# A change to a kernel

A Trainium2 kernel in Tile. Each change is traced through the code before it is run; then its result is given, and at the end why.

## The inputs

From the reference program:

~~~python
D_MODEL = 1024
BATCH = 1
SEQ = 512
DEPTH = 2
N_EVEN = (DEPTH + 1) // 2
N_ODD = DEPTH // 2
D_A = D_MODEL // 2
D_B = D_MODEL // 2
CONV_A = 31
CONV_B = 3
D_IN_EVEN = 2 * D_A + 3 * D_B
D_RNN = D_MODEL
RNN_BLOCK = 256
RNN_HEADS = D_RNN // RNN_BLOCK
CONV_C = 4
LRU_C = 8.0
N_EXPERTS = 16
N_EXPERT_GROUPS = 4
EXPERTS_PER_GROUP = N_EXPERTS // N_EXPERT_GROUPS
TOP_K = 2
D_EXPERT = D_MODEL
MOE_BLOCK = 128
LN_EPS = 1e-5
ALPHA = (2.0 * DEPTH) ** 0.25
BETA = (8.0 * DEPTH) ** -0.25
kernel_name = "hybrid_conformer_shortconv_rglru_grouped_moe_deepnorm"
_drawn_inputs = setup_inputs
def setup_inputs(seed: int = 0) -> dict:
    key = jax.random.key(seed)
    ks = jax.random.split(key, 26)
    nrm = lambda k, shape, s: jax.random.normal(k, shape, jnp.float32) * s
    a0 = jax.random.uniform(ks[19], (N_ODD, D_RNN), jnp.float32, 0.9, 0.999)
    s0 = a0 ** (1.0 / LRU_C)
    lam = jnp.log(s0) - jnp.log1p(-s0)
    return {
        "x": nrm(ks[0], (BATCH, SEQ, D_MODEL), 1.0),
        "ln1_g": 1.0 + nrm(ks[1], (DEPTH, D_MODEL), 0.02),
        "ln1_b": nrm(ks[2], (DEPTH, D_MODEL), 0.02),
        "ln2_g": 1.0 + nrm(ks[3], (DEPTH, D_MODEL), 0.02),
        "ln2_b": nrm(ks[4], (DEPTH, D_MODEL), 0.02),
        "even_w_in": nrm(ks[5], (N_EVEN, D_MODEL, D_IN_EVEN), D_MODEL ** -0.5),
        "even_a_dw": nrm(ks[6], (N_EVEN, CONV_A, D_A), CONV_A ** -0.5),
        "even_a_dw_b": nrm(ks[7], (N_EVEN, D_A), 0.02),
        "even_a_ln_g": 1.0 + nrm(ks[8], (N_EVEN, D_A), 0.02),
        "even_a_ln_b": nrm(ks[9], (N_EVEN, D_A), 0.02),
        "even_b_dw": nrm(ks[10], (N_EVEN, CONV_B, D_B), CONV_B ** -0.5),
        "even_w_out": nrm(ks[11], (N_EVEN, D_A + D_B, D_MODEL), BETA * (D_A + D_B) ** -0.5),
        "odd_w_in": nrm(ks[12], (N_ODD, D_MODEL, 2 * D_RNN), D_MODEL ** -0.5),
        "odd_c_dw": nrm(ks[13], (N_ODD, CONV_C, D_RNN), CONV_C ** -0.5),
        "odd_c_dw_b": nrm(ks[14], (N_ODD, D_RNN), 0.02),
        "odd_w_gate_a": nrm(ks[15], (N_ODD, RNN_HEADS, RNN_BLOCK, RNN_BLOCK), RNN_BLOCK ** -0.5),
        "odd_b_gate_a": nrm(ks[16], (N_ODD, RNN_HEADS, RNN_BLOCK), 0.02),
        "odd_w_gate_x": nrm(ks[17], (N_ODD, RNN_HEADS, RNN_BLOCK, RNN_BLOCK), RNN_BLOCK ** -0.5),
        "odd_b_gate_x": nrm(ks[18], (N_ODD, RNN_HEADS, RNN_BLOCK), 0.02),
        "odd_lam": lam,
        "odd_w_out": nrm(ks[20], (N_ODD, D_RNN, D_MODEL), BETA * D_RNN ** -0.5),
        "w_router": nrm(ks[21], (D_MODEL, N_EXPERTS), D_MODEL ** -0.5),
        "b_router": nrm(ks[22], (N_EXPERTS,), 0.01),
        "moe_w1": nrm(ks[23], (DEPTH, N_EXPERTS, D_MODEL, D_EXPERT), D_MODEL ** -0.5),
        "moe_w3": nrm(ks[24], (DEPTH, N_EXPERTS, D_MODEL, D_EXPERT), D_MODEL ** -0.5),
        "moe_w2": nrm(ks[25], (DEPTH, N_EXPERTS, D_EXPERT, D_MODEL), BETA * D_EXPERT ** -0.5),
    }
def setup_inputs(seed=0):
    import zlib
    import numpy as np
    out = dict(_drawn_inputs(seed))
    spreads = {}
    factors = {'even_a_ln_g': 3.03, 'even_a_ln_b': 4.335, 'odd_b_gate_a': 32.962, 'odd_b_gate_x': 8.0}
    for name, (base, spread) in spreads.items():
        noise = np.random.default_rng([zlib.crc32(name.encode()), seed]).standard_normal(out[name].shape)
        drawn = base * np.exp(spread * noise) if base else spread * noise
        out[name] = __import__('jax').numpy.asarray(drawn.astype(out[name].dtype))
    for name, factor in factors.items():
        out[name] = (out[name] * factor).astype(out[name].dtype)
    return out
~~~

## The kernel

This version passes the check below. Parts that the changes do not touch are left out, as marked.

~~~python
import math
from collections import deque
from contextlib import ExitStack
import concourse.bass as bass
import concourse.tile as tile
from concourse import mybir
from concourse.bass import ds
from concourse.masks import make_identity
from concourse._compat import with_exitstack
F32 = mybir.dt.float32
F32R = mybir.dt.float32r
BF = mybir.dt.bfloat16
I32 = mybir.dt.int32
AF = mybir.ActivationFunctionType
OP = mybir.AluOpType
AX = mybir.AxisListType
P = 128
T = 512
NT = T // P
D = 1024
KD = D // P
HALF = 512
E = 16
NG = 4
EPG = E // NG
EPS = 1e-5
ALPHA = 4.0 ** 0.25
LRU_C = 8.0
NV = 42
NW = 12
def pt(ap, p=P):
    return ap.rearrange("(k p) n -> p k n", p=p)
class Stream:
    def __init__(self, k, cap):
        self.k, self.cap = k, cap
        self.queue, self.live, self.ready = deque(), deque(), deque()
        self.lead = 0
        self.low(k.nc.vector)
    def plan(self, n, src):
        self.queue.append((n, src))
    def plan_cols(self, w, c):
        self.plan(KD, pt(w)[:, :, c * P:(c + 1) * P])
    def plan_rows(self, w, k):
        self.plan(1, pt(w)[:, k:k + 1])
    def plan_expert(self, w1, w3, w2):
        for h in range(2):
            for k in range(0, KD, 2):
                for w in (w1, w3):
                    self.plan(2, pt(w)[:, k:k + 2, h * HALF:(h + 1) * HALF])
        for k in range(KD):
            self.plan_rows(w2, k)
    def pump(self, cap=None):
        while self.queue and len(self.live) < (self.cap if cap is None else cap):
            n, src = self.queue.popleft()
            raw = self.k.V([P, n, D // n], F32, "raw")
            self.k.nc.sync.dma_start(raw, src)
            self.live.append((n, raw))
    def split(self):
        if not self.live:
            self.pump(1)
        n, raw = self.live.popleft()
        wh = self.k.V([P, n, D // n], F32R, "wh")
        wl = self.k.V([P, n, D // n], F32R, "wl")
        self.k.nc.scalar.activation(wh, raw, AF.Copy)
        self.lo[0].tensor_tensor(wl, raw, wh.bitcast(F32), op=OP.subtract)
        self.lo.rotate(-1)
        self.pump()
        return wh, wl
    def low(self, *engines):
        self.lo = deque(engines)
    def get(self):
        w = self.ready.popleft() if self.ready else self.split()
        self.ahead()
        return w
    def ahead(self):
        while len(self.ready) < self.lead and (self.live or self.queue):
            self.ready.append(self.split())
class Trunk:
    def __init__(self, ctx, tc, I, out, dbg=None):
        self.tc, self.nc, self.I, self.out = tc, tc.nc, I, out
        self.dbg = dbg or {}
        self.cp = ctx.enter_context(tc.tile_pool(name="consts", bufs=1))
        self.vp = ctx.enter_context(tc.tile_pool(name="vp", bufs=NV))
        self.wp = ctx.enter_context(tc.tile_pool(name="wp", bufs=NW))
        self.sp = ctx.enter_context(tc.tile_pool(name="small", bufs=3))
        self.pp = ctx.enter_context(tc.tile_pool(name="psum", bufs=8, space=bass.MemoryType.PSUM))
        self.n = 0
        self.kept = None
        self.ws = Stream(self, 4)
    def nm(self, s):
        self.n += 1
        return f"{s}{self.n}"
    def take(self, pool, shape, dt, s, tag):
        if self.kept is None:
            return pool.tile(list(shape), dt, name=self.nm(s), tag=tag)
        key = (tag, s, tuple(shape))
        if key not in self.kept:
            self.kept[key] = pool.tile(list(shape), dt, name=self.nm(s), tag=tag)
        return self.kept[key]
    def V(self, shape, dt=F32, s="v"):
        return self.take(self.vp, shape, dt, s, "v")
    def W(self, shape, dt=F32, s="w"):
        return self.take(self.wp, shape, dt, s, "w")
    def bank(self, shape=(P, HALF), s="b"):
        return self.take(self.pp, shape, F32, s, "b")
    def C(self, shape, dt=F32, s="c"):
        n = self.nm(s)
        return self.cp.tile(shape, dt, name=n, tag=n)
    def S(self, shape, dt=F32, s="s", bufs=3):
        return self.sp.tile(shape, dt, name=self.nm(s), tag=s, bufs=bufs)
    def hilo(self, hi, lo, src, act=True):
        if act:
            self.nc.scalar.activation(hi, src, AF.Copy)
        else:
            self.nc.vector.tensor_copy(hi, src)
        self.nc.vector.tensor_tensor(lo, src, hi.bitcast(F32), op=OP.subtract)
    def identity(self):
        self.ident = self.C([P, P])
        make_identity(self.nc, self.ident)
        t = self.C([P, 1])
        self.nc.scalar.activation(t, self.ident[:, 0:1], AF.Sigmoid)
    def consts(self):
        nc = self.nc
        self.identr = self.C([P, P], F32R)
        nc.vector.tensor_copy(self.identr, self.ident)
        self.ones = self.C([P, P], BF)
        nc.vector.memset(self.ones, 1.0)
        self.tri = self.C([P, P], BF)
        nc.gpsimd.affine_select(out=self.tri, in_=self.ones, pattern=[[1, P]], compare_op=OP.is_gt,
                                fill=0.0, base=0, channel_multiplier=-1)
        it = self.C([P, P], F32)
        nc.gpsimd.iota(it, pattern=[[1, P]], base=0, channel_multiplier=0,
                       allow_small_or_imprecise_dtypes=True)
        self.iota = self.C([P, P], BF)
        nc.vector.tensor_scalar(self.iota, it, 1.0, None, op0=OP.add)
        ip = self.C([P, 1], F32)
        nc.gpsimd.iota(ip, pattern=[[0, 1]], base=0, channel_multiplier=1,
                       allow_small_or_imprecise_dtypes=True)
        self.dum = self.C([P, 2], F32)
        nc.vector.tensor_scalar(self.dum[:, 0:1], ip, float(T), None, op0=OP.add)
        nc.vector.tensor_scalar(self.dum[:, 1:2], self.dum[:, 0:1], -1.0, None, op0=OP.mult)
        self.desc = self.C([P, E], F32)
        nc.vector.tensor_scalar(self.desc, it[:, 0:E], -1.0, float(E), op0=OP.mult, op1=OP.add)
        self.aux = self.C([P, NT, E, 6], BF)
        for t in range(NT):
            nc.gpsimd.memset(self.aux[:, t, :, 0:1], float(t * P))
        nc.vector.tensor_copy(self.aux[:, :, :, 1:2].rearrange("p t e o -> p (t e o)"),
                              ip[:, 0:1].broadcast_to([P, NT * E]))
        nc.gpsimd.memset(self.aux[:, :, :, 2:3], 1.0)
        self.mhalf = self.C([P, 8], F32)
        nc.vector.memset(self.mhalf, -0.5)
        self.wr = self.C([P, KD, E], F32)
        nc.scalar.dma_start(self.wr, pt(self.I["w_router"]))
        self.br = self.C([1, E], F32)
        br = self.I["b_router"]
        nc.scalar.dma_start(self.br, bass.AP(tensor=br.tensor, offset=br.offset, ap=[[0, 1], [1, E]]))
        self.one = self.C([1, P], F32)
        nc.vector.memset(self.one, 1.0)
    def param_rows(self, rows, width, q):
        src = self.V([P, 1024], F32, "prow")
        self.nc.vector.memset(src[:, 0:width], 0.0)
        o = 0
        for r in rows:
            q.dma_start(src[o:o + r.shape[0], 0:width], r)
            o += r.shape[0]
        return src, width, o
    def channel_params(self, src, width, n, res):
        nc = self.nc
        for c0 in range(0, width // P, 4):
            ps = self.bank([P, 4, P], "pp")
            for c in range(4):
                nc.tensor.transpose(ps[:, c], src[:, (c0 + c) * P:(c0 + c + 1) * P], self.ident)
            nc.vector.tensor_copy(res[:, c0:c0 + 4, :], ps[:, :, 0:n])
    def bcast_rows(self, vec, s):
        t = self.V([P, D], F32, s)
        self.nc.scalar.dma_start(t, bass.AP(tensor=vec.tensor, offset=vec.offset, ap=[[0, P], [1, D]]))
        return t
    def stats(self, parts):
        st = self.S([P, 2, 6], F32, "bst")
        for h, q in enumerate(parts):
            self.nc.vector.bn_stats(st[:, h], q)
        return self.moments(st[:, 0:len(parts)])
    def moments(self, st):
        nc = self.nc
        mv = self.S([P, 5], F32, "mv", bufs=4)
        nc.vector.bn_aggr(mv[:, 0:2], st)
        nc.vector.tensor_scalar(mv[:, 2:3], mv[:, 1:2], EPS, None, op0=OP.add)
        nc.gpsimd.tensor_tensor(mv[:, 3:4], mv[:, 2:3], self.mhalf[:, 0:1], op=OP.pow)
        return mv
    def halves(self, z, n=HALF):
        return [z[:, h * n:(h + 1) * n] for h in range(2)]
    def turn_half(self, xs):
        res = []
        for b in range(KD // 2):
            ps = self.bank([P, 2, 2 * P], "xp")
            for j in range(2):
                for t, x in enumerate(xs):
                    self.nc.tensor.transpose(ps[:, j, t * P:(t + 1) * P],
                                             x[:, (2 * b + j) * P:(2 * b + j + 1) * P], self.ident)
            res.append(ps)
        return res
    def scaled(self, ps, b, gb, on_act):
        nc = self.nc
        v = self.W([P, 2, 2 * P], F32, "xv")
        for j in range(2):
            g = gb[:, 2 * b + j]
            if on_act:
                nc.scalar.activation(v[:, j], ps[:, j], AF.Identity, bias=g[:, 1:2], scale=g[:, 0:1])
            else:
                nc.vector.tensor_scalar(v[:, j], ps[:, j], g[:, 0:1], g[:, 1:2], op0=OP.mult, op1=OP.add)
        return v
    def split_half(self, xT, src, b, half):
        c = slice(half * 2 * P, (half + 1) * 2 * P)
        if b not in xT:
            xT[b] = [self.V([P, 2, T], F32R, "xT") for _ in range(2)]
        hi, lo = xT[b]
        self.hilo(hi[:, :, c], lo[:, :, c], src)
    def pairs_in(self, xT):
        return [(xT[k // 2][0][:, k % 2], xT[k // 2][1][:, k % 2]) for k in range(KD)]
    def mm3(self, ps, pairs):
        nc = self.nc
        n = len(pairs)
        for i, ((ah, al), (bh, bl)) in enumerate(pairs):
            nc.tensor.matmul(ps, ah, bh, start=(i == 0), stop=False)
            nc.tensor.matmul(ps, ah, bl, start=False, stop=False)
        for i, ((ah, al), (bh, bl)) in enumerate(pairs):
            nc.tensor.matmul(ps, al, bh, start=False, stop=(i == n - 1))
    def project_in(self, xT, w):
        wh, wl = w
        ps = self.bank()
        self.mm3(ps, [((wh[:, k], wl[:, k]), xT[k]) for k in range(KD)])
        return ps
    def out_begin(self, korder):
        self.wo, self.wo_left, self.po = {}, list(korder), {}
    def out_weights(self, n):
        for _ in range(min(n, len(self.wo_left))):
            self.wo[self.wo_left.pop(0)] = self.ws.get()
    def out_part(self, t, ks, mix, first, last):
        nc = self.nc
        if first:
            self.po[t] = [self.bank(), self.bank()]
        for i, k in enumerate(ks):
            while k not in self.wo:
                self.out_weights(1)
            mh, ml = mix(k, t)
            wh, wl = self.wo[k]
            for a, w in ((mh, wh), (ml, wh), (mh, wl)):
                for h in range(2):
                    nc.tensor.matmul(self.po[t][h], a, w[:, 0, h * HALF:(h + 1) * HALF],
                                     start=(first and i == 0 and a is mh and w is wh),
                                     stop=(last and i == len(ks) - 1 and w is wl))
    def out_finish(self, t, x, g, b):
        v = self.nc.vector
        z = self.V([P, D], F32, "z")
        zh = self.halves(z)
        st = self.S([P, 2, 6], F32, "bst")
        for h, ps in enumerate(self.po.pop(t)):
            v.scalar_tensor_tensor(zh[h], self.halves(x)[h], ALPHA, ps, op0=OP.mult, op1=OP.add)
            v.bn_stats(st[:, h], zh[h])
        mv = self.moments(st)
        for q, gh, bh in zip(zh, self.halves(g), self.halves(b)):
            v.scalar_tensor_tensor(q, q, mv[:, 0:1], gh, op0=OP.subtract, op1=OP.mult)
            v.scalar_tensor_tensor(q, q, mv[:, 3:4], bh, op0=OP.mult, op1=OP.add)
        return z
    def plan_even(self):
        self.order0 = []
        for i in range(4):
            self.order0 += [i, 4 + i]
        for i in range(4):
            self.order0 += [12 + i, 16 + i, 8 + i]
        ks = self.korder(0)
        for idx, c in enumerate(self.order0):
            self.ws.plan_cols(self.I["even_w_in"][0], c)
            if idx >= 12:
                self.ws.plan_rows(self.I["even_w_out"][0], ks.pop(0))
    def korder(self, layer):
        return list(range(KD)) if layer else [4, 5, 6, 7, 0, 1, 2, 3]
    def conv_mixer(self, xT, prm, hook):
        nc, ws = self.nc, self.ws
        W_A, B_A, W_B = 0, 31, 34
# ... lines 281 to 283 left out
        def conv_v(i, av):
            acc = self.bank(s="cv")
            nc.scalar.activation(acc, av, AF.Identity, bias=prm[:, i, B_A:B_A + 1],
                                 scale=prm[:, i, W_A + 30:W_A + 31])
            o = acc
            for s in list(range(2, 31)) + [1]:
                if s == 1:
                    o = self.conv[i] = self.W([P, T], F32, "cacc")
                    nc.vector.tensor_copy(o[:, 0:1], acc[:, 0:1])
                nc.vector.scalar_tensor_tensor(o[:, s:], av[:, 0:T - s], prm[:, i, 30 - s:31 - s],
                                               acc[:, s:], op0=OP.mult, op1=OP.add)
                yield
        def conv_g(i, av):
            acc = self.W([P, T], F32, "cacc")
            nc.scalar.activation(acc, av, AF.Identity, bias=prm[:, i, B_A:B_A + 1],
                                 scale=prm[:, i, W_A + 30:W_A + 31])
            self.conv[i] = acc
            for s in range(1, 31):
                tmp = self.W([P, T], F32, "ctmp")
                nc.scalar.activation(tmp[:, 0:T - s], av[:, 0:T - s], AF.Copy, scale=prm[:, i, 30 - s:31 - s])
                nc.gpsimd.tensor_tensor(acc[:, s:], acc[:, s:], tmp[:, 0:T - s], op=OP.add)
                yield
        def taps(n):
            while n > 0 and (active or todo):
                while todo and len(active) < 2:
                    active.append(todo.popleft())
                g = active.pop(0)
                try:
                    next(g)
                    active.append(g)
                    n -= 1
                except StopIteration:
                    pass
# ... lines 317 to 362 left out
    def even_out(self, prm, xs, g, b):
        nc = self.nc
        G_A, BE_A = 32, 33
        nt, am = {}, {}
        def norm(t):
            ps = self.bank()
            for i in range(4):
                nc.tensor.transpose(ps[:, i * P:(i + 1) * P], self.conv[i][:, t * P:(t + 1) * P], self.ident)
            mv = self.stats([ps])
            nt[t] = self.W([P, HALF], F32, "nt")
            nc.vector.tensor_scalar(nt[t], ps, mv[:, 0:1], mv[:, 3:4], op0=OP.subtract, op1=OP.mult)
        def back(t):
            ps = self.bank([P, 4, P])
            for i in range(4):
                nc.tensor.transpose(ps[:, i], nt[t][:, i * P:(i + 1) * P], self.ident)
            sl = self.W([P, 4, P], F32, "sl")
            for i in range(4):
                nc.scalar.activation(sl[:, i], ps[:, i], AF.Silu,
                                     bias=prm[:, i, BE_A:BE_A + 1], scale=prm[:, i, G_A:G_A + 1])
            am[t] = self.V([P, 2, 4, P], F32R, "mixa")
            self.hilo(am[t][:, 0], am[t][:, 1], sl)
        def mix(k, t):
            if k < 4:
                return am[t][:, 0, k], am[t][:, 1, k]
            return tuple(self.mixb[k][:, j, t * P:(t + 1) * P] for j in range(2))
        A, B = [0, 1, 2, 3], [4, 5, 6, 7]
        x1 = {}
        def finish(t):
            x1[t] = self.out_finish(t, xs.pop(0), g, b)
# ... lines 392 to 410 left out
        ws.cap = 9
        ws.pump()
        self.out_part(3, B, mix, True, False)
        self.router_tile(1, x1.pop(1))
# ... lines 415 to 417 left out
        ws.cap = 11
        ws.lead = 4
        ws.ahead()
        ws.low(nc.vector)
# ... lines 422 to 424 left out
        I, ws = self.I, self.ws
# ... lines 426 to 460 left out
    def rglru_mixer(self, xT, prm, hook):
        nc, ws, v, lsc = self.nc, self.ws, self.nc.vector, self.lsc
        W_C, B_C, B_GA, B_GX = 0, 4, 5, 6
# ... lines 464 to 480 left out
        def finish(c):
            y = ys.pop(c)
            v.tensor_tensor(y, y, hs.pop(c), op=OP.mult)
            m = self.V([P, 2, T], F32R, "mixo")
            self.hilo(m[:, 0], m[:, 1], y, False)
            self.mixo[c] = m
# ... lines 487 to 502 left out
        def gates(h):
            tp, t1 = [], []
            for i in range(2):
                j = 2 * h + i
                got = []
                for w, bias in ((wg[h // 2][0], B_GA), (wg[h // 2][1], B_GX)):
                    wh, wl = w
                    c0, k0 = i * P, 2 * (h % 2)
                    ps = self.bank()
                    self.mm3(ps, [((wh[:, k0 + q, c0:c0 + P], wl[:, k0 + q, c0:c0 + P]), xch[2 * h + q])
                                  for q in range(2)])
                    s = self.W([P, T], F32, "gt")
# ... lines 515 to 558 left out
    def out_end(self, t, x, g, b):
        ws = self.ws
        ws.cap = 16
        ws.pump()
        self.router_tile(t, self.out_finish(t, x, g, b), True)
        ws.cap = 24
        ws.pump()
        ws.lead = 2
    def odd_out(self, xs, g, b):
        def mix(k, t):
            return tuple(self.mixo[k][:, j, t * P:(t + 1) * P] for j in range(2))
# ... lines 570 to 572 left out
        for t in range(NT):
# ... lines 574 to 576 left out
            if t:
                ws.cap = 5 + 2 * t
                ws.pump()
            if t == NT - 1:
                ws.low(nc.gpsimd, nc.vector)
                ws.lead = 4
                ws.ahead()
                ws.low(nc.vector)
# ... lines 585 to 588 left out
    def router_begin(self):
        self.lg = self.bank([P, NT, E], "lg")
        self.x1d = self.tc.dram_tile([T + P, D], F32, name=self.nm("x1d"))
        self.acc = self.tc.dram_tile([T + P, D], F32, name=self.nm("acc"))
# ... lines 593 to 615 left out
    def route(self):
        nc, v = self.nc, self.nc.vector
        G4 = NT * NG
        def s(w, dt=F32):
            return self.S([P, G4, w], dt, f"rt{w}{'b' if dt == BF else ''}", bufs={4: 8, 1: 10}.get(w, 3))
        def b(ap, n):
            return ap.broadcast_to([P, ap.shape[1], n])
        def tg(ap):
            return ap.rearrange("p (t g) o -> p t (g o)", g=NG)
# ... lines 625 to 702 left out
    def slots(self, cols, between=None):
        nc, v = self.nc, self.nc.vector
        n = len(cols)
        ps = self.bank([P, n, 6], "sl")
        ii = self.S([P, 4], I32, "ii", bufs=8)
        u = self.S([P, 4], F32, "su", bufs=3)
        sg = self.S([P, 4], F32, "sg", bufs=8)
        res = [(ii[:, i:i + 1], sg[:, i:i + 1]) for i in range(n)]
        mid = 6 if between is None else 3
        for i, (pos, aux) in enumerate(cols):
            S = self.W([P, NT, P], BF, "S")
            for t in range(NT):
                v.tensor_scalar(S[:, t], self.iota, pos[:, t:t + 1], None, op0=OP.is_equal)
            for t in range(NT):
                nc.tensor.matmul(ps[:, i, 0:mid], S[:, t], aux(t)[:, 0:mid], start=(t == 0), stop=(t == NT - 1))
        v.tensor_scalar(u[:, 0:n], ps[:, :, 2], self.dum[:, 1:2], self.dum[:, 0:1], op0=OP.mult, op1=OP.add)
        v.tensor_tensor(u[:, 0:n], u[:, 0:n], ps[:, :, 0], op=OP.add)
        v.tensor_tensor(ii[:, 0:n], u[:, 0:n], ps[:, :, 1], op=OP.add)
        if between is not None:
            between(res)
            ps = self.bank([P, n, 6], "sl")
            for t in range(NT):
                nc.tensor.matmul(ps[:, 0, mid:], S[:, t], aux(t)[:, mid:], start=(t == 0), stop=(t == NT - 1))
        v.tensor_reduce(sg[:, 0:n], ps[:, :, 3:6], axis=AX.X, op=OP.add)
        return res
    def gather(self, slot):
        xe = self.V([P, D], F32, "xe")
        self.nc.gpsimd.indirect_dma_start(
            out=xe, out_offset=None, in_=self.x1d[:, :],
            in_offset=bass.IndirectOffsetOnAxis(ap=slot[0], axis=0))
        return xe
    def expert_in(self, xe):
        nc = self.nc
        th = self.V([P, KD, P], F32R, "xeh")
        tl = self.V([P, KD, P], F32R, "xel")
        for h in range(2):
            ps = self.bank([P, 4, P])
            for i in range(4):
                k = 4 * h + i
                nc.tensor.transpose(ps[:, i], xe[:, k * P:(k + 1) * P], self.ident)
            self.hilo(th[:, 4 * h:4 * h + 4], tl[:, 4 * h:4 * h + 4], ps)
        return th, tl
    def mm_unit(self, pss, stat, w, first, last):
        nc = self.nc
        wh, wl = w
        n = len(stat)
        for a, q, end in ((0, wh, False), (1, wh, False), (0, wl, True)):
            for i in range(n):
                for j, ps in enumerate(pss):
                    nc.tensor.matmul(ps, stat[i][a], q[:, i, j * HALF:(j + 1) * HALF],
                                     start=(first and i == 0 and a == 0 and not end),
                                     stop=(last and i == n - 1 and end))
    def expert(self, xeT, get, hook):
        nc = self.nc
        th, tl = xeT
        xs = [(th[:, k], tl[:, k]) for k in range(KD)]
        hts, hm = {}, {}
        def hidden(h, p1, p3):
            s = self.W([P, HALF], F32, f"hs{h}")
            nc.scalar.activation(s, p1, AF.Silu)
            nc.vector.tensor_tensor(s, s, p3, op=OP.mult)
            hm[h] = s
        def turn(h):
            ps = self.bank([P, 4, P])
            for i in range(4):
                nc.tensor.transpose(ps[:, i], hm[h][:, i * P:(i + 1) * P], self.ident)
            m = self.V([P, 2, 4, P], F32R, f"ht{h}")
            self.hilo(m[:, 0], m[:, 1], ps)
            for i in range(4):
                hts[4 * h + i] = (m[:, 0, i], m[:, 1, i])
        for u in range(24):
            w = get()
            if u < 16:
                h, k, which = u // 8, u % 8 // 2 * 2, u % 2
                if u % 8 == 0:
                    p13 = [self.bank(s="p1"), self.bank(s="p3")]
                self.mm_unit([p13[which]], xs[k:k + 2], w, k == 0, k == KD - 2)
                if u % 8 == 7:
                    hidden(h, *p13)
            else:
                if u == 16:
                    ys = [self.bank(s="y0"), self.bank(s="y1")]
                self.mm_unit(ys, [hts[u - 16]], w, u == 16, u == 23)
            if u == 11:
                turn(0)
            if u == 17:
                turn(1)
            hook(u)
        return ys
    def scatter(self, ys, slot):
        nc = self.nc
        y = self.V([P, D], F32, "y")
        for h in range(2):
            nc.scalar.activation(y[:, h * HALF:(h + 1) * HALF], ys[h], AF.Identity, scale=slot[1])
        nc.gpsimd.indirect_dma_start(
            out=self.acc[:, :], out_offset=bass.IndirectOffsetOnAxis(ap=slot[0], axis=0),
            in_=y, in_offset=None, compute_op=OP.add)
    def moe(self, layer):
        nc, tc = self.nc, self.tc
        slots, nxt = {}, {}
        def fill(es, between=None):
            for e, s in zip(es, self.slots([(self.pos[:, :, e], lambda t, e=e: self.aux[:, t, e])
                                            for e in es], between)):
                slots[e] = s
        def first(res):
            nxt["xe"] = self.gather(res[0])
            self.gates_out()
        fill([0], first)
        self.extra_blocks()
        fill([1, 2, 3])
        nxt[0] = self.expert_in(nxt.pop("xe"))
        self.ws.cap = 30
        self.ws.pump()
        for e in range(E):
            if e == E - 1:
                with tc.If(self.nextra > 0):
                    it = self.S([P, 1], F32, "it", bufs=1)
                    nc.vector.memset(it, 0.0)
                    self.kept = {}
                    with tc.For_i(0, self.nextra, 1):
                        self.extra(layer, it)
                    self.kept = None
            def hook(u):
                if u == 0 and e + 1 < E:
                    nxt["xe"] = self.gather(slots[e + 1])
                if u == 4 and e % 4 == 1 and e + 3 < E:
                    fill(list(range(e + 3, e + 7)))
                if u == 13 and e + 1 < E:
                    nxt[e + 1] = self.expert_in(nxt.pop("xe"))
                if e == E - 2:
                    if u == 0:
                        self.ws.cap = 8
                    if u == 20:
                        self.place_rows(slots[E - 1][0])
                if e == E - 1:
                    if u == 2:
                        self.base_begin()
                    if 10 <= u < 14:
                        self.base_split(u - 10)
                    if u == 21:
                        self.ws.lead = 0
            ys = self.expert(nxt.pop(e), self.ws.get, hook)
            if e < E - 1:
                self.scatter(ys, slots.pop(e))
        yh = self.V([P, 2, HALF], F32R, "yh")
        yl = self.V([P, 2, HALF], F32R, "yl")
        gate = slots[E - 1][1]
        for t in range(NT - 1):
            self.base_mm(t)
        for h in range(2):
            nc.scalar.activation(yh[:, h], ys[h], AF.Copy, scale=gate)
            nc.vector.scalar_tensor_tensor(yl[:, h], ys[h], gate, yh[:, h].bitcast(F32),
                                           op0=OP.mult, op1=OP.subtract)
        self.yhl = (yh, yl)
    def place_rows(self, tok):
        nc = self.nc
        it = self.W([P, T], F32, "it")
        nc.gpsimd.iota(it, pattern=[[1, T]], base=0, channel_multiplier=0, allow_small_or_imprecise_dtypes=True)
        self.place = self.W([P, T], F32R, "place")
        tf = self.S([P, 1], F32, "tok", bufs=1)
        nc.vector.tensor_copy(tf, tok)
        nc.vector.tensor_scalar(self.place, it, tf, None, op0=OP.is_equal)
    def base_begin(self):
        nc = self.nc
        self.bz, self.bs, self.bp = [], {}, {}
        for t in range(NT):
            z = self.V([P, D], F32, "az")
            nc.gpsimd.dma_start(z, self.acc[t * P:(t + 1) * P])
            self.bz.append(z)
    def base_split(self, t):
        z = self.bz[t]
        h, l = self.V([P, D], F32R, "azh"), self.V([P, D], F32R, "azl")
        self.hilo(h, l, z)
        self.bs[t] = (h, l)
        self.bz[t] = None
    def base_mm(self, t):
        self.bp[t] = [self.bank(), self.bank()]
        for h, ps in enumerate(self.bp[t]):
            for i, q in enumerate(self.bs[t]):
                self.nc.tensor.matmul(ps, self.identr, q[:, h * HALF:(h + 1) * HALF], start=(i == 0), stop=False)
    def total(self, t):
        if t not in self.bp:
            self.base_mm(t)
        pss = self.bp.pop(t)
        for i, q in enumerate(self.yhl):
            for h, ps in enumerate(pss):
                self.nc.tensor.matmul(ps, self.place[:, t * P:(t + 1) * P], q[:, h], start=False, stop=(i == 1))
        return pss
    def extra(self, layer, it):
        nc, v, I = self.nc, self.nc.vector, self.I
        f = self.S([P, 4, E], F32, "xf", bufs=1)
        g = self.S([P, 4], F32, "xg", bufs=1)
        v.tensor_scalar(f[:, 0], self.cum, it, None, op0=OP.is_le)
        v.tensor_reduce(g[:, 0:1], f[:, 0], axis=AX.X, op=OP.add)
        v.tensor_tensor(f[:, 0], f[:, 0], self.cum, op=OP.mult)
        v.tensor_reduce(g[:, 1:2], f[:, 0], axis=AX.X, op=OP.max)
        v.tensor_tensor(g[:, 2:3], g[:, 1:2], it, op=OP.subtract)
        v.tensor_scalar(g[:, 2:3], g[:, 2:3], float(P), -float(P), op0=OP.mult, op1=OP.add)
        v.tensor_scalar(it, it, 1.0, None, op0=OP.add)
        ei = self.S([P, 1], I32, "xei", bufs=1)
        v.tensor_copy(ei, g[:, 0:1])
        er = nc.sync.value_load(ei[0:1, 0:1], min_val=0, max_val=E - 1)
        v.tensor_scalar(g[:, 3:4], g[:, 0:1], -1.0, float(E), op0=OP.mult, op1=OP.add)
        v.tensor_scalar(f[:, 1], self.desc, g[:, 3:4], None, op0=OP.is_equal)
        t = self.S([P, NT, E], F32, "xp", bufs=1)
        v.tensor_tensor(t, self.pos, f[:, 1:2].broadcast_to([P, NT, E]), op=OP.mult)
        pos = self.S([P, NT], F32, "xpos", bufs=1)
        v.tensor_reduce(pos, t, axis=AX.X, op=OP.add)
        v.tensor_scalar(pos, pos, g[:, 2:3], None, op0=OP.add)
        ax = self.W([P, NT, 6, E], F32, "xax")
        v.tensor_tensor(ax.rearrange("p t c e -> p (t c) e"),
                        self.auxT(), f[:, 1:2].broadcast_to([P, NT * 6, E]), op=OP.mult)
        af = self.S([P, NT, 6], F32, "xaf", bufs=1)
        v.tensor_reduce(af, ax, axis=AX.X, op=OP.add)
        a6 = self.S([P, NT, 6], BF, "xa6", bufs=1)
        v.tensor_copy(a6, af)
        slot, = self.slots([(pos, lambda t: a6[:, t])])
        xe = self.gather(slot)
        st = Stream(self, 1)
        st.lead = 0
        st.plan_expert(*(I[n][layer][ds(er, 1)].rearrange("o k n -> (o k) n")
                         for n in ("moe_w1", "moe_w3", "moe_w2")))
        self.scatter(self.expert(self.expert_in(xe), st.get, lambda u: None), slot)
    def auxT(self):
        t = self.W([P, NT, 6, E], F32, "xat")
        for i in range(NT):
            self.nc.vector.tensor_copy(t[:, i], self.aux[:, i].rearrange("p e c -> p c e"))
        return t.rearrange("p t c e -> p (t c) e")
@with_exitstack
def build(ctx, tc, I, out, dbg=None, stop=None):
    k = Trunk(ctx, tc, I, out, dbg)
    nc = tc.nc
    ctx.enter_context(tc.manual_schedule())
    ws = k.ws
    k.identity()
    xt = []
    for t in range(NT):
        x = k.V([P, D], F32, "x")
        nc.sync.dma_start(x, I["x"][0][t * P:(t + 1) * P])
        xt.append(x)
    k.plan_even()
    for layer in range(2):
        for e in range(E):
            ws.plan_expert(I["moe_w1"][layer][e], I["moe_w3"][layer][e], I["moe_w2"][layer][e])
        if layer == 0:
            k.plan_odd()
    ws.pump(4)
    rows0 = k.param_rows([I["even_a_dw"][0], I["even_a_dw_b"], I["even_a_ln_g"], I["even_a_ln_b"],
                          I["even_b_dw"][0]], 512, nc.gpsimd)
    rows1 = k.param_rows([I["odd_c_dw"][0], I["odd_c_dw_b"], I["odd_b_gate_a"].rearrange("o h n -> o (h n)"),
                          I["odd_b_gate_x"].rearrange("o h n -> o (h n)"), I["odd_lam"],
                          I["ln2_g"][0:1], I["ln2_b"][0:1]], 1024, nc.gpsimd)
    xT = {}
    for h in range(2):
        for b, ps in enumerate(k.turn_half(xt[2 * h:2 * h + 2])):
            k.split_half(xT, ps, b, h)
    xt = None
    xT = k.pairs_in(xT)
    ws.cap, ws.lead = 4, 2
    prm, prm1 = k.C([P, 4, 37]), k.C([P, KD, 10])
    def hook(idx):
        if idx == 1:
            k.channel_params(*rows0, prm)
        if idx == 2:
            ws.low(nc.gpsimd)
            ws.cap = 8
        if idx == 3:
            k.consts()
            k.router_begin()
        if idx == 5:
            k.channel_params(*rows1, prm1)
            k.lru_scale(prm1[:, :, 7])
        if idx == 12:
            ws.low(nc.gpsimd, nc.vector)
        if idx == 14:
            ws.cap = 6
    k.conv_mixer(xT, prm, hook)
    xT = None
    g1 = k.bcast_rows(I["ln1_g"][0], "g1")
    b1 = k.bcast_rows(I["ln1_b"][0], "b1")
    xs = []
    for t in range(NT):
        x = k.V([P, D], F32, "xr")
        nc.scalar.dma_start(x, I["x"][0][t * P:(t + 1) * P])
        xs.append(x)
    ws.low(nc.vector)
    ws.lead, ws.cap = 0, 5
    k.even_out(prm, xs, g1, b1)
    g1 = b1 = None
    k.route()
    k.moe(0)
    x2d = tc.dram_tile([T, D], F32, name="x2d")
    xT, ns, mvs, turned = {}, [], [], []
    gb = prm1[:, :, 8:10]
    def normalise(t):
        mv, pss = mvs[t]
        nc.vector.scalar_tensor_tensor(mv[:, 4:5], mv[:, 0:1], -1.0, mv[:, 3:4], op0=OP.mult, op1=OP.mult)
        n = k.V([P, D], F32, "n2")
        for q, ps in zip(k.halves(n), pss):
            nc.scalar.activation(q, ps, AF.Identity, bias=mv[:, 4:5], scale=mv[:, 3:4])
        ns.append(n)
    for t in range(NT + 1):
        if t < NT:
            pss = k.total(t)
            if t == 0:
                k.base_mm(NT - 1)
            mvs.append((k.stats(pss), pss))
        if t:
            normalise(t - 1)
    ws.lead = 2
    ws.low(nc.gpsimd)
    ws.ahead()
    for h in range(2):
        turned.append(k.turn_half(ns[2 * h:2 * h + 2]))
    for b in range(KD // 2):
        v1 = k.scaled(turned[1][b], b, gb, False)
        k.split_half(xT, k.scaled(turned[0][b], b, gb, True), b, 0)
        k.split_half(xT, v1, b, 1)
    g2 = k.bcast_rows(I["ln2_g"][0], "g2")
    b2 = k.bcast_rows(I["ln2_b"][0], "b2")
    for t in range(NT):
        nc.gpsimd.tensor_tensor(ns[t], ns[t], g2, op=OP.mult)
        nc.gpsimd.tensor_tensor(ns[t], ns[t], b2, op=OP.add)
        nc.gpsimd.dma_start(x2d[t * P:(t + 1) * P], ns[t])
    ns = mvs = turned = g2 = b2 = None
    xT = k.pairs_in(xT)
    k.router_begin()
    ws.cap = 5
    ws.low(nc.vector)
    late = []
    def hook(item):
        if item == "x3":
            ws.lead = 3
            ws.low(nc.gpsimd, nc.vector)
        if item == "y3":
            ws.lead = 2
        if item == "y4":
            late.append(k.bcast_rows(I["ln1_g"][1], "g1"))
            late.append(k.bcast_rows(I["ln1_b"][1], "b1"))
        if item == "y5":
            for t in range(NT):
                x = k.V([P, D], F32, "xr")
                nc.scalar.dma_start(x, x2d[t * P:(t + 1) * P])
                late.append(x)
    k.rglru_mixer(xT, prm1, hook)
    xT = None
    ws.low(nc.vector)
    ws.lead = 0
    k.odd_out(late[2:], late[0], late[1])
    late.clear()
    k.route()
    k.moe(1)
    g2 = k.bcast_rows(I["ln2_g"][1], "g2")
    b2 = k.bcast_rows(I["ln2_b"][1], "b2")
    for t in range(NT):
        pss = k.total(t)
        mv = k.stats(pss)
        z = k.V([P, D], F32, "z2")
        for h, q in enumerate(k.halves(z)):
            nc.vector.scalar_tensor_tensor(q, pss[h], mv[:, 0:1], k.halves(g2)[h], op0=OP.subtract, op1=OP.mult)
        nc.vector.scalar_tensor_tensor(z, z, mv[:, 3:4], b2, op0=OP.mult, op1=OP.add)
        nc.sync.dma_start(out[0][t * P:(t + 1) * P], z)
_INS = ['x', 'ln1_g', 'ln1_b', 'ln2_g', 'ln2_b', 'even_w_in', 'even_a_dw', 'even_a_dw_b', 'even_a_ln_g',
        'even_a_ln_b', 'even_b_dw', 'even_w_out', 'odd_w_in', 'odd_c_dw', 'odd_c_dw_b', 'odd_w_gate_a',
        'odd_b_gate_a', 'odd_w_gate_x', 'odd_b_gate_x', 'odd_lam', 'odd_w_out', 'w_router', 'b_router',
        'moe_w1', 'moe_w3', 'moe_w2']
_OUT = ((1, 512, 1024), 'float32')
def kernel(**inputs):
    import numpy as _np
    import concourse.bacc as _bacc
    import concourse.tile as _tile
    from concourse import mybir as _mybir
    from concourse.bass_utils import run_bass_kernel_spmd as _run
    nc = _bacc.Bacc("TRN2", target_bir_lowering=False, num_devices=1)
    arrays, aps = {}, {}
    for name in _INS:
        a = _np.ascontiguousarray(inputs[name])
        arrays[f"in_{name}_dram"] = a
        aps[name] = nc.dram_tensor(f"in_{name}_dram", a.shape, _mybir.dt.from_np(a.dtype), kind="ExternalInput").ap()
    shape, dtype = _OUT
    out = nc.dram_tensor("out_0_dram", shape, _mybir.dt.from_np(_np.dtype(dtype)), kind="ExternalOutput").ap()
    with _tile.TileContext(nc) as tc:
        build(tc, aps, out)
    r = _run(nc, [arrays], core_ids=[0])
    return r.results[0]["out_0_dram"]
~~~

## The check

Each version is built for the chip and then run in the instruction-level simulator with its race detector on. The run must end, and the outputs must be finite and agree with the reference within bounds. A version can fail by a data race, a semaphore race, a deadlock, NaN or inf, wrong values, a read of memory that it has not written, or a refusal by the build. The simulator fills memory that was never written with NaN and refuses most reads of bytes that still belong to an earlier tile. Tile gives a tile its slot at its first write; tiles of one tag take their slots in the order in which the code first writes them, while other ready work may be reordered; a deadlock over slots is found when the kernel is built. The race detector takes semaphore waits and drains, with what follows from them, as order. Queue order serves between TensorE's matmuls and transposes, except in the row-tile case below; on another engine it does not order a compute instruction's write after an earlier compute instruction's read, whatever the distance. It also counts as data races, when nothing orders them, two engines on one PSUM bank and 32-partition quadrant, reads included; two matmuls from different row tiles of one tiling mode into one bank and quadrant; and two Pool instructions in which different Q7 cores both read or both write the same 16 partitions, the cores being counted from each operand's start partition. A wait on an engine's compute instruction covers its earlier compute instructions. Most reads of SBUF or PSUM bytes last written under another tensor's name are refused, padding included.

## Change 1, to the kernel above

~~~diff
--- before.py
+++ after.py
@@ -34,8 +34,10 @@
     def __init__(self, k, cap):
         self.k, self.cap = k, cap
         self.queue, self.live, self.ready = deque(), deque(), deque()
-        self.lead = 0
+        self.lead = self.loads = self.splits = 0
         self.low(k.nc.vector)
+    def tile(self, n, dt, s):
+        return self.k.V([P, D], dt, s).rearrange("p (n c) -> p n c", n=n)
     def plan(self, n, src):
         self.queue.append((n, src))
     def plan_cols(self, w, c):
@@ -52,15 +54,17 @@
     def pump(self, cap=None):
         while self.queue and len(self.live) < (self.cap if cap is None else cap):
             n, src = self.queue.popleft()
-            raw = self.k.V([P, n, D // n], F32, "raw")
+            raw = self.tile(n, F32, f"raw{self.loads % 6}")
+            self.loads += 1
             self.k.nc.sync.dma_start(raw, src)
             self.live.append((n, raw))
     def split(self):
         if not self.live:
             self.pump(1)
         n, raw = self.live.popleft()
-        wh = self.k.V([P, n, D // n], F32R, "wh")
-        wl = self.k.V([P, n, D // n], F32R, "wl")
+        wh = self.tile(n, F32R, f"wh{self.splits % 3}")
+        wl = self.tile(n, F32R, f"wl{self.splits % 3}")
+        self.splits += 1
         self.k.nc.scalar.activation(wh, raw, AF.Copy)
         self.lo[0].tensor_tensor(wl, raw, wh.bitcast(F32), op=OP.subtract)
         self.lo.rotate(-1)
@@ -918,10 +922,11 @@
         v.tensor_copy(a6, af)
         slot, = self.slots([(pos, lambda t: a6[:, t])])
         xe = self.gather(slot)
-        st = Stream(self, 1)
-        st.lead = 0
+        st = Stream(self, 4)
+        st.lead = 2
         st.plan_expert(*(I[n][layer][ds(er, 1)].rearrange("o k n -> (o k) n")
                          for n in ("moe_w1", "moe_w3", "moe_w2")))
+        st.pump()
         self.scatter(self.expert(self.expert_in(xe), st.get, lambda u: None), slot)
     def auxT(self):
         t = self.W([P, NT, 6, E], F32, "xat")
~~~

### Trace

1. The hunks, in order.
- Hunk 1: `Stream.__init__` gains the counters `loads` and `splits`; a new helper `tile` allocates `V([P, D], dt, s)` (pool `vp`, tag "v") and views it as `p n c`.
- Hunk 2: `pump` takes `raw` from `tile` under the name `raw{loads % 6}`; `split` takes `wh` and `wl` under `wh{splits % 3}` and `wl{splits % 3}`.
- Hunk 3: in `extra`, inside `tc.If` and `tc.For_i`, the stream goes from cap 1, lead 0 to cap 4, lead 2, and `st.pump()` runs before `expert_in`.

2. The main stream `ws`. Outside the loop `self.kept` is None, so `take` returns a fresh tile on every call and the suffix only alters the name. The old shapes in the printed lines, [P, 8, 128], [P, 2, 512] and [P, 1, 1024], hold 4096 bytes per partition, as [P, 1024] does. The view of n = 2 has dims (partition, 2 step 512, 512 step 1), all inside one row. The Trainium skill, "SBUF — State Buffer", says that partitions come from dim 0 alone and later dims step along the partition; the largest step here is 1024 elements of a 1024-element row with count 1, so nothing leaves the row. `wh.bitcast(F32)` applies to a view of 4-byte elements and keeps the addresses. The order of "v" allocations on `ws` is unchanged.

3. Tiles kept in the loop. With `self.kept = {}` the key is `(tag, s, tuple(shape))`. Before: raw, wh and wl in two shapes each ([P,2,512] and [P,1,1024]) make 6 tiles; with xe, xeh, xel, ht0, ht1 and y the total is 12 "v" slots. After: the shape is always (P, D), so 6 raw + 3 wh + 3 wl = 12 tiles, plus the same 6, total 18. The growth is 6 slots of the NV = 42. SBUF bytes do not change, as `bufs=NV` is fixed.

4. Can a raw tile be overwritten before it is split? The plan has 16 + 8 = 24 units. `st.pump()` loads units 0..3 into raw0..raw3. In `split`, unit j is popped, its two readers (`activation(wh, raw, ...)`, `tensor_tensor(wl, raw, ...)`) are traced, and then `self.pump()` loads unit j+4.
- split 0: reads raw0, loads unit 4 into raw4.
- split 1: loads unit 5 into raw5.
- split 2: loads unit 6 into raw0, whose readers were traced in split 0.
- split 12: reads raw0 (unit 12), loads unit 16 into raw4, last read in split 10.
- split 19: loads unit 23 into raw5, last read in split 17.
At most 4 of the 6 are live, so each load follows the readers of the old content in trace order, and Tile tracks that write-after-read on the tile. Unit 16 uses n = 1 on the same tensor raw4 that held an n = 2 unit; both DMAs write all 1024 columns under the same name.

5. Can wh or wl be overwritten before the matmuls read it? `get` returns unit u and `ahead` fills `ready` to 2.
- get 0: split 0, then splits 1 and 2, into wh0, wh1, wh2; `mm_unit` for unit 0 is then traced.
- get 1: pops unit 1, split 3 writes wh0, read by unit 0, already traced.
- get 10: split 12 writes wh0, last read by unit 9; unit 10 sits in wh1, unit 11 in wh2.
- get 21: split 23 writes wh2, last read by unit 20. Gets 22 and 23 split nothing.
Units u, u+1, u+2 are distinct modulo 3. `expert` uses `w` only in the `mm_unit` directly after `w = get()`, and the hook is `lambda u: None`. The ring of 3 is exactly enough, so the values stay right.

6. The loop trips. The body is traced once; 24 loads and 24 splits drain `queue`, `live` and `ready` within a trip, and every tile is written in the body before it is read. The loads now precede `expert_in`; they depend on `er`, from `nc.sync.value_load`, which is traced earlier on the same sync engine that issues them. They read only weight inputs.

7. How many "v" slots are held across the `If`? It comes at `e == E - 1`, before `self.expert(nxt.pop(e), ...)`. A slot stays held when its tile is read after the block.
- `nxt[15]`: xeh and xel, 2 slots.
- `ws.live`: `self.ws.cap = 8` at u == 0 of expert 14. The cap was 30, so `live` shrinks by one per split for 24 splits, from 30 to 8 after 22 splits and is then refilled to 8. In layer 1 the queue holds only the rest of expert 15's 24 units, and `live` likewise ends at 8. So 8 slots.
- `ws.ready`: `out_end` sets `ws.lead = 2`, while `even_out` and `odd_out` set 4 at some point; the order of these lines is partly left out. With lead 2 this is 4 slots, with lead 4 it is 8.
- `y` of expert 14 is read by its scatter, traced before the `If`, and is released by it.
- Tiles held by `route`, `router_tile`, `gates_out` and `extra_blocks` are left out.

8. The sum. With cap 30 in steady state, the passing code holds 30 raw, 2 times lead ready tiles, the current pair and xeh/xel. With lead 4 that gives 30 + 8 + 2 + 2 = 42 before ht0, ht1, xe and y, which exceeds the pool; lead 2 gives 30 + 4 + 2 + 2 = 38 plus those four, which fits 42. So lead 2 agrees with the constants. At the `If`: 2 + 8 + 4 = 14 held, plus 18 in the loop, 32 of 42. Even lead 4 gives 18 + 18 = 36. The same steady-state count suggests little room for long-lived "v" tiles from the omitted functions, so the margin of 10 likely stands.

9. Other pools. The PSUM keys (sl, b, p1, p3, y0, y1) and the "w" tiles in `extra` are untouched. No PSUM operand is new. The engines are as before: ScalarE writes wh, `self.lo` is `nc.vector` from `__init__`. The ScalarE splits now come earlier among the `hidden` and `hilo` activations; each waits only on matmuls of unit u-1, traced before it, so no cycle forms. A load waits on split j-2, also traced earlier.

10. Several DMAs in flight. Up to 4 loads now overlap in the loop. The Trainium skill, "DMA: Bandwidth & Descriptors", warns that DMAs sharing a semaphore can satisfy each other's wait. The kernel sets no semaphore by hand; Tile assigns them, and each load has its own destination tile.

11. Weighing. No fault follows from the printed lines. The riskiest new access is the write of split u+2 into `wh{splits % 3}` and `wl{splits % 3}`; it is closed by `w = get()` being followed at once by `mm_unit`, so unit u-1 is fully traced. The slot count, 32 of 42, rests partly on omitted lines. The forecast is a pass, with a slot deadlock as the remaining risk.

Verdict before the run: it passes the check (chance of passing: 85 in 100).

### Result

The version passed the check.

## Why change 1 passed

A near version deadlocked:

~~~text
DeadlockException: Deadlock detected!
Tile xe1716_7180 (needed by I-7110, BassTileConditionalBlock from kernel.py::820) is waiting for a slot of tag 'v' of pool 'vp' (bufs=42); only 14 of that tag's slots are held (by raw01613_6732, raw01632_6810, raw11616_6744, raw11699_7096, raw21619_6756, raw31622_6768, raw41625_6780, raw51628_6792, wh11695_7082, wh21697_7092, wl11696_7083, wl21698_7093, xeh1667_6967, xel1668_6968), but this control-flow block can't start until as many are free as its body uses.
If the tiles on a line above must be live at the same time, raise bufs= for their tag or give some of them another tag.
  line 1087, in kernel: with _tile.TileContext(nc) as tc:
~~~

From that version to this one:

~~~diff
--- before.py
+++ after.py
@@ -37,4 +37,6 @@
         self.lead = self.loads = self.splits = 0
         self.low(k.nc.vector)
+    def tile(self, n, dt, s):
+        return self.k.V([P, D], dt, s).rearrange("p (n c) -> p n c", n=n)
     def plan(self, n, src):
         self.queue.append((n, src))
@@ -53,5 +55,5 @@
         while self.queue and len(self.live) < (self.cap if cap is None else cap):
             n, src = self.queue.popleft()
-            raw = self.k.V([P, n, D // n], F32, f"raw{self.loads % 6}")
+            raw = self.tile(n, F32, f"raw{self.loads % 6}")
             self.loads += 1
             self.k.nc.sync.dma_start(raw, src)
@@ -61,6 +63,6 @@
             self.pump(1)
         n, raw = self.live.popleft()
-        wh = self.k.V([P, n, D // n], F32R, f"wh{self.splits % 3}")
-        wl = self.k.V([P, n, D // n], F32R, f"wl{self.splits % 3}")
+        wh = self.tile(n, F32R, f"wh{self.splits % 3}")
+        wl = self.tile(n, F32R, f"wl{self.splits % 3}")
         self.splits += 1
         self.k.nc.scalar.activation(wh, raw, AF.Copy)
~~~

The tight place is the count of "v" slots at `tc.If(self.nextra > 0)`. The deciding rule comes from the near version's message: the block "can't start until as many are free as its body uses".

The body's count comes from the code: `key = (tag, s, tuple(shape))` keeps one tile per name and shape. The message lists 14 held slots (8 raw, 2 wh, 2 wl, xeh, xel), so 42 − 14 = 28 are free.

The near version allocates `[P, n, D // n]`. Units 0..15 have n = 2 and units 16..23 have n = 1, and each group visits all 6 raw names and all 3 wh and wl names. That makes 12 + 6 + 6 = 24 tiles. With xe, xeh, xel, ht0, ht1 and y the total is 30, above 28, so xe1716_7180 gets no slot. The message does not print the body's count; 30 is counted from the code.

Here `self.k.V([P, D], dt, s)` gives one shape per name: 6 + 3 + 3 + 6 = 18, within 28. The kernel before the change also keyed by two shapes, but with one name each it needed only 12.

The values hold because `mm_unit` follows `w = get()`, and units u, u+1, u+2 differ modulo 3.

On a chip. No chip run of this version is shown, and a pass in the simulator leaves that open.

The trace in hindsight. Steps 3 and 8 decided it: one shape per name, 18 tiles, 14 held, 32 of 42. The near version's message lists those 14, settling the doubt over lead 2 and over tiles from left-out functions, on which steps 7 and 8 rested by inference.

Step 7, "for 24 splits", is false: the cap is set after `get()` at u = 0, leaving 23; `live` still ends at 8.

Step 9, "waits only on matmuls of unit u-1", is false: the activation also waits on its raw load and on the earlier VectorE read of wh. Both are traced earlier, so no cycle forms.

Step 6 is too wide twice. Only the first 4 loads precede `expert_in`; the other 20 are issued from `split`. And `it`, set by `memset` before the loop, is read in the body before it is written there.

Step 10, "Up to 4 loads", is false: 4 bounds `live` in trace order, but a load follows the readers of its raw tile six units back, so up to 6 may be in flight. Each still has its own tile.

Step 11 called the wh ring the riskiest new access but left a slot deadlock as the remaining risk, and that is where the near version broke.

To carry over. When a change adds rotating tile names inside a `tc.If` or `tc.For_i` body whose tiles are cached by name and shape, count the distinct keys, names times shapes. Compare that count with `bufs` minus the slots of that tag held across the block.
